# A change to a kernel

A Trainium2 kernel in raw Bass. Each change is traced through the code before it is run; then its result is given, and at the end why.

## The inputs

From the reference program:

~~~python
D_MODEL = 1024
BATCH = 1
SEQ = 256
DEPTH = 2
N_MIXERS = 2
HEAD_DIM = 64
N_Q_HEADS = D_MODEL // HEAD_DIM
N_KV_HEADS = N_Q_HEADS // 4
GQA_GROUP = N_Q_HEADS // N_KV_HEADS
WINDOW = 128
BLOCK = 128
ROT_DIM = HEAD_DIM // 4
ROPE_THETA = 500000.0
LRU_WIDTH = D_MODEL
LRU_BLOCKS = 4
LRU_BLOCK_W = LRU_WIDTH // LRU_BLOCKS
CONV_WIDTH = 4
CONV_LEFT = 2
LRU_C = 8.0
N_EXPERTS = 16
EXPERT_FF = D_MODEL
CAPACITY_FACTOR = 2
LN_EPS = 1e-5
ALPHA = (2 * DEPTH) ** 0.25
BETA = (8 * DEPTH) ** -0.25
N_ATTN_LAYERS = (DEPTH + 1) // 2
N_LRU_LAYERS = DEPTH // 2
GRID_W = 64
CTX_LEN = 256
DEEPNORM_ALPHA = (2 * DEPTH) ** 0.25
DEEPNORM_BETA = (8 * DEPTH) ** -0.25
LN_EPS_2 = 1e-6
N_EVEN = (DEPTH + 1) // 2
N_ODD = DEPTH // 2
GLA_HEADS = 4
GLA_DK = 64
GLA_DV = 128
GLA_QK_W = GLA_HEADS * GLA_DK
GLA_V_W = GLA_HEADS * GLA_DV
GLA_GATE_RANK = 16
GLA_TAU = 16.0
GLA_CHUNK = 64
MLA_HEADS = 8
MLA_NOPE = 64
MLA_ROPE = 32
MLA_V = 64
MLA_Q_RANK = 256
MLA_KV_RANK = 128
Q_BLOCK = 128
def setup_inputs(seed=0):
    out = dict(first_inputs(seed))
    for name, value in second_inputs(seed + 1).items():
        if name != "x":
            out[name + "_2"] = value
    return out
def setup_inputs(seed=0):
    import zlib
    import numpy as np
    out = dict(_drawn_inputs(seed))
    spreads = {}
    factors = {'attn_sink': 8.0,
     'lru_b_rgate': 8.0,
     'lru_b_igate': 8.0,
     'ctx_2': 3.227,
     'ada_b_2': 4.372,
     'gla_b_2': 7.516,
     'gla_norm_g_2': 8.0,
     'mla_q_norm_g_2': 8.0,
     'mla_w_uq_2': 3.756,
     'mla_kv_norm_g_2': 8.0,
     'sgu_b_2': 4.807}
    for name, (base, spread) in spreads.items():
        noise = np.random.default_rng([zlib.crc32(name.encode()), seed]).standard_normal(out[name].shape)
        drawn = base * np.exp(spread * noise) if base else spread * noise
        out[name] = __import__('jax').numpy.asarray(drawn.astype(out[name].dtype))
    for name, factor in factors.items():
        out[name] = (out[name] * factor).astype(out[name].dtype)
    return out
~~~

## The kernel

This version passes the check below. Parts that the changes do not touch are left out, as marked.

~~~python
from contextlib import ExitStack
import numpy as np
import concourse.bass as bass
from concourse import mybir
F32 = mybir.dt.float32
U32 = mybir.dt.uint32
F32R = mybir.dt.float32r
ACT = mybir.ActivationFunctionType
ALU = mybir.AluOpType
AX = mybir.AxisListType
P = 128
D = 1024
S = 256
H = S // P
T = D // P
# ... lines 16 to 19 left out
UNIT = 4096
# ... lines 21 to 37 left out
GH, GK, GV, GR, GCH = 4, 64, 128, 16, 64
# ... lines 39 to 50 left out
NG = 4
# ... lines 52 to 63 left out
ODD_W = (("f", 0), ("sv", 1536), ("su", 1024), ("fg", 512), ("sg", 2048))
CTX_W = {18: ("ctx_kv", C_GK, 512), 20: ("ctx_v_lr", C_GV + 256, 256 + 2 * GR), 22: ("ctx_ckr", C_CKV, CKR)}
# ... lines 66 to 105 left out
    def tell(self, name, *events, by=1):
        self.count[name] = self.count.get(name, 0) + by
        for event in events:
            self.value[event] = (self.sem(name), self.count[name])
        return self.sem(name), by
    def after(self, *event):
        if self.counting:
            return self.value.get(event, (None, 0))
        return self.value[event]
    def now(self, name):
        return self.sem(name), self.count[name]
class Counted:
    def then_inc(self, sem, by):
        return self
# ... lines 120 to 129 left out
    def wait_ge(self, sem, value):
        if self.counting or value <= self.passed.get(id(sem), 0):
            return
        self.passed[id(sem)] = value
        self.engine.wait_ge(sem, value)
# ... lines 135 to 144 left out
        self.bn_stats, self.bn_aggr = pick(engine.bn_stats), pick(engine.bn_aggr)
class ScalarEngine(Engine):
    def bind(self, engine, pick):
        self.copy, self.activation = pick(engine.copy), pick(engine.activation)
# ... lines 149 to 151 left out
class Memory:
    def __init__(self, nc):
        self.nc, self.base, self.at = nc, -(-nc.sbuf_base // 32) * 32, 0
        self.size = (nc.sbuf_top - self.base) // 4
    def place(self, name, at, dims, dt=F32):
        n = int(np.prod(dims))
        assert at + n <= self.size, (name, at + n, self.size)
        handle = self.nc.alloc_sbuf_tensor_at(name, [P, *dims], dt, offset=self.base + 4 * at)
        return handle[tuple(slice(None) for _ in range(len(dims) + 1))]
# ... lines 161 to 197 left out
        at = state["at"] % SLOTS
# ... lines 199 to 222 left out
    for i, (name, _) in enumerate(EVEN_W):
# ... lines 224 to 232 left out
    for name, _ in ODD_W:
# ... lines 234 to 238 left out
class Program:
    def __init__(self, nc, sig, buf, dram, out, rows_dram, counting):
        self.nc, self.sig, self.B, self.d, self.out, self.rows_dram = nc, sig, buf, dram, out, rows_dram
        sig.counting, sig.count = counting, {}
# ... lines 243 to 262 left out
        at = {n: slot for n, slot, _ in self.B.units}
# ... lines 264 to 268 left out
        sig, a = self.sig, self.a
        raw, hi = self.plain(name), self.B.slot_r[self.B.place_of[f"{name}_hi"]]
        before = self.B.before_of[f"{name}_hi"]
# ... lines 272 to 277 left out
    def split_weights_vector(self, name, n=UNIT, rounded_here=False):
        sig, v = self.sig, self.v
        raw, hi = self.plain(name), self.B.slot_r[self.B.place_of[f"{name}_hi"]]
        lo = self.B.slot_r[self.B.place_of[name]]
        if name != "qkv2":
            v.wait_ge(*sig.after("arrived", name))
        if rounded_here and self.B.before_of[f"{name}_hi"] is not None:
            v.wait_ge(*sig.after("free", self.B.before_of[f"{name}_hi"]))
        for i in range(4):
            c = slice(i * n // 4, (i + 1) * n // 4)
            if rounded_here:
                v.tensor_copy(hi[:, c], raw[:, c]).then_inc(*sig.tell("weights_rounded_here", ("rounded", name, i)))
            v.wait_ge(*sig.after("rounded", name, i))
            v.tensor_tensor(lo[:, c], raw[:, c], hi[:, c], ALU.subtract).then_inc(*sig.tell("weights_split", ("weights", name, i)))
    def turn_x_tensor(self, stage, banks):
        sig, pe, x = self.sig, self.pe, self.B.x
        for half in range(H):
# ... lines 295 to 302 left out
        sig, a = self.sig, self.a
# ... lines 304 to 307 left out
    def split_x_vector(self, stage, banks, hi, lo):
        sig, v = self.sig, self.v
        for pair in range(T // 2):
            flat = lambda x: x[:, 2 * pair:2 * pair + 2, :].rearrange("p a b -> p (a b)")
# ... lines 312 to 316 left out
        sig, pe = self.sig, self.pe
        for half in range(H):
# ... lines 319 to 330 left out
        sig, a, d = self.sig, self.a, self.d
        _, gain, bias, i = next(s for s in STAGES if s[0] == stage)
# ... lines 333 to 336 left out
        sig, v, B = self.sig, self.v, self.B
# ... lines 338 to 341 left out
        sig, v, B = self.sig, self.v, self.B
# ... lines 343 to 355 left out
        sig, g, B = self.sig, self.g, self.B
# ... lines 357 to 361 left out
        sig, v, x = self.sig, self.v, self.B.x
        for half in range(H):
# ... lines 364 to 371 left out
        sig, sp, d, B = self.sig, self.sp, self.d, self.B
        sp.dma_start(B.ident, d["k_ident"]).then_inc(*sig.tell("ident_loaded", ("ident",), by=16))
        x_rows = d["x"].rearrange("o (h p) d -> p (o h) d", p=P)
        for half in range(H):
            sp.dma_start(B.x[:, half, :], x_rows[:, half, :]).then_inc(*sig.tell(f"x{half}_loaded", ("x", "input", half), by=16))
        for name, slot, before in B.units:
# ... lines 378 to 392 left out
        for half in range(H):
# ... lines 394 to 397 left out
        sig, sp, d, B = self.sig, self.sp, self.d, self.B
        sp.dma_start(B.window, d["k_window"]).then_inc(*sig.tell("window_loaded", ("window",), by=16))
        for dst, key in ((B.gain, "ln_mix_g"), (B.bias, "ln_mix_b")):
            sp.dma_start(dst, d[key][0].partition_broadcast(P)).then_inc(*sig.tell("first_rows", ("rows", "attention"), by=16))
    def unit_parts(self, name, slot):
# ... lines 403 to 421 left out
        if name.startswith("ctx"):
            _, c0, c = next(w for w in CTX_W.values() if w[0] == name)
# ... lines 424 to 440 left out
    def feature_pair(self, stage, name, w, cols, h, bank, width=P):
        sig, pe = self.sig, self.pe
        for k, c in enumerate(cols):
            for t in range(T):
                pe.wait_ge(*sig.after("weights", name, t // 2))
                pe.wait_ge(*sig.after("features", stage, t // 2))
                last = self.product(bank[0:width, k * S:(k + 1) * S], (w[0][:, t, c:c + width], w[1][:, t, c:c + width]),
                                    (h[0][:, t], h[1][:, t]), start=(t == 0), stop=(t == T - 1))
        return last
    def token_half(self, stage, name, w, c, n, h, half, bank):
        sig, pe = self.sig, self.pe
        rows = slice(half * P, (half + 1) * P)
        for t in range(T):
            pe.wait_ge(*sig.after("weights", name, t // 2))
            pe.wait_ge(*sig.after("features", stage, t // 2))
            last = self.product(bank[:, 0:n], (h[0][:, t, rows], h[1][:, t, rows]), (w[0][:, t, c:c + n], w[1][:, t, c:c + n]),
                                start=(t == 0), stop=(t == T - 1))
        return last
# ... lines 459 to 464 left out
        sig, pe, B, K = self.sig, self.pe, self.B, self.B.bank
# ... lines 466 to 497 left out
        for half in range(H):
# ... lines 499 to 557 left out
    def take_qkv(self, c, half):
        psum = self.B.bank[self.QKV_BANKS[c][half]]
        if c < 2:
            dst = self.B.qkv[:, half, c * 768:c * 768 + 512]
# ... lines 562 to 564 left out
        sig, v, B = self.sig, self.v, self.B
# ... lines 566 to 580 left out
        sig, v, B, K = self.sig, self.v, self.B, self.B.bank
# ... lines 582 to 586 left out
        v.tensor_copy(*self.take_qkv(2, 1)).then_inc(*sig.tell("vector_moved", ("qkv_taken", 2, 1)))
# ... lines 588 to 594 left out
        v.tensor_copy(*self.take_qkv(0, 1)).then_inc(*sig.tell("vector_moved", ("qkv_taken", 0, 1)))
        for c, half in ((2, 0), (2, 1), (0, 0), (0, 1)):
# ... lines 597 to 599 left out
        v.tensor_copy(B.columns, K[6][:, 0:96]).then_inc(*sig.tell("vector_moved", ("columns",)))
        v.wait_ge(*sig.after("qT_turned", 0))
        v.tensor_copy(B.qT[:, 0:2, :].rearrange("p a b -> p (a b)"), K[self.QT_BANKS[0]]).then_inc(*sig.tell("vector_moved", ("qT", 0)))
        v.wait_ge(*sig.after("qkv", 1, 1))
        v.tensor_copy(*self.take_qkv(1, 1)).then_inc(*sig.tell("vector_moved", ("qkv_taken", 1, 1)))
# ... lines 605 to 632 left out
                v.tensor_copy(B.qT[:, 4:6, :].rearrange("p a b -> p (a b)"), K[self.QT_BANKS[2]]).then_inc(*sig.tell("vector_moved", ("qT", 2)))
# ... lines 634 to 636 left out
                v.tensor_copy(B.o[:, i // 2, :], K[self.O_BANKS[i // 2 % 2]][:, 0:S]).then_inc(*sig.tell("vector_moved", ("o", i // 2)))
        self.residual_vector("attention", [K[i] for i in self.OUT_BANKS])
    def attention_scalar(self):
        sig, a, B, K, d = self.sig, self.a, self.B, self.B.bank, self.d
        for dst, src in ((B.sink, d["attn_sink"].rearrange("o h -> (o h)").partition_broadcast(P)), (B.rope, d["k_rope"]),
                         (B.slot_no, d["k_slot"]), (B.router, d["moe_w_router"].rearrange("l (p t) e -> p l t e", t=T))):
# ... lines 643 to 680 left out
    def attention_pool(self):
        sig, g, B, d = self.sig, self.g, self.B, self.d
# ... lines 683 to 688 left out
        for name, key, at in COLUMNS:
            a = d[key]
            names = " ".join(["a", "b", "c"][:len(a.shape) - 1])
            flat = a.rearrange(f"{names} (n k) -> ({names} n) k", k=P)
# ... lines 693 to 695 left out
        for half in range(H):
            self.norm_pool("attention", half)
    def modulation_tensor(self, layer, c):
        sig, pe, B = self.sig, self.pe, self.B
        w = self.plain(f"ada{layer}{c}").rearrange("p (t c) -> p t c", t=T)
        bank = B.bank[6 + c // 4][:, c % 4 * P:c % 4 * P + P]
# ... lines 702 to 707 left out
    def modulation_vector(self, layer):
        sig, v, B = self.sig, self.v, self.B
        v.wait_ge(*sig.after("ada_bias", layer))
        for first in (0, 4):
            n = min(4, NA - first)
            v.wait_ge(*sig.after("modulation_summed", layer, first + n - 1))
            for j in range(PACK):
                part = B.ada_rows[32 * j:32 * j + 2, first:first + n, :]
# ... lines 716 to 718 left out
        sig, g, B = self.sig, self.g, self.B
# ... lines 720 to 725 left out
        sig, g, B = self.sig, self.g, self.B
# ... lines 727 to 736 left out
        sig, v, B = self.sig, self.v, self.B
# ... lines 738 to 749 left out
        sig, pe, B = self.sig, self.pe, self.B
        for _ in range(14):
# ... lines 752 to 779 left out
        for half in range(H):
            tokens(f"v0{half}", "ctx_kv", wk, 256, 256, half)
        yield
        for half in range(H):
# ... lines 784 to 791 left out
        for half in range(H):
# ... lines 793 to 823 left out
        sig, v, B = self.sig, self.v, self.B
        for _ in range(6):
# ... lines 826 to 830 left out
        for _ in range(6):
            yield
        v.wait_ge(*sig.after("ctx_loaded"))
        for half in range(H):
# ... lines 835 to 843 left out
        for half in range(H):
# ... lines 845 to 910 left out
    def side_scalar(self):
        sig, a, B = self.sig, self.a, self.B
        for _ in range(14 + 4):
# ... lines 914 to 936 left out
        for dd in range(2):
            for i in range(2):
# ... lines 939 to 942 left out
                part = B.ctx_sums[:, 1:S + 1] if dd == 0 else B.ctx_sums[:, 0:S]
# ... lines 944 to 953 left out
        sig, g, B, d = self.sig, self.g, self.B, self.d
        self.modulation_store_pool(0)
        for _ in range(7):
# ... lines 957 to 960 left out
        for _ in range(7):
# ... lines 962 to 964 left out
        for _ in range(4 + 5):
# ... lines 966 to 970 left out
        sig, a = self.sig, self.a
        for i, part in enumerate(parts):
# ... lines 973 to 976 left out
        sig, v = self.sig, self.v
# ... lines 978 to 980 left out
        sig, g = self.sig, self.g
# ... lines 982 to 984 left out
        sig, v = self.sig, self.v
        self.rms_vector(f"{who}_latent", ss, KVR)
        v.wait_ge(*sig.after("root_mean", f"{who}_latent"))
        for half in range(H):
# ... lines 989 to 991 left out
        sig, pe, B = self.sig, self.pe, self.B
        pe.wait_ge(*sig.after("latents_scaled", who))
        for half in range(H):
# ... lines 995 to 1003 left out
        pe, B = self.pe, self.B
# ... lines 1005 to 1014 left out
        sig, a = self.sig, self.a
# ... lines 1016 to 1023 left out
        sig, v = self.sig, self.v
# ... lines 1025 to 1029 left out
        sig, pe, B, K = self.sig, self.pe, self.B, self.B.bank
# ... lines 1031 to 1036 left out
        for half in range(H):
            pe.wait_ge(*sig.after("x", BEFORE[stage], half))
        for half in range(H):
# ... lines 1040 to 1046 left out
        for half in range(H):
# ... lines 1048 to 1054 left out
        for half in range(H):
# ... lines 1056 to 1059 left out
        for half in range(H):
# ... lines 1061 to 1076 left out
        for half in range(H):
# ... lines 1078 to 1148 left out
        sig, v, B, K = self.sig, self.v, self.B, self.B.bank
# ... lines 1150 to 1165 left out
        for half in range(H):
# ... lines 1167 to 1173 left out
        for _ in range(CAP // 8):
# ... lines 1175 to 1188 left out
        for half in range(H):
# ... lines 1190 to 1193 left out
        for half in range(H):
# ... lines 1195 to 1200 left out
            v.tensor_copy(B.xs[:, t, :], K[(2, 3, 4, 0, 1)[t % 5]]).then_inc(*sig.tell("vector_moved", ("gathered", stage, t)))
        v.wait_ge(*sig.after("back_turned", stage, 1))
        v.tensor_copy(B.back[:, 2:4, :].rearrange("p a b -> p (a b)"), K[1]).then_inc(*sig.tell("vector_moved", ("back", stage, 1)))
        for half in range(H):
# ... lines 1205 to 1238 left out
        sig, a, B, K = self.sig, self.a, self.B, self.B.bank
# ... lines 1240 to 1245 left out
        for half in range(H):
            a.copy(B.x_high[:, half, :], B.x[:, half, :]).then_inc(*sig.tell("x_high", ("x_high", stage, half)))
        a.wait_ge(*sig.after("top_logit", stage))
        for half in range(H):
# ... lines 1250 to 1279 left out
        for half in range(H):
# ... lines 1281 to 1325 left out
    def recurrent_vector(self):
# ... lines 1327 to 1357 left out
        for pair in range(0, T, 2):
            for j in range(CW):
                for f in (pair, pair + 1):
                    tap = B.padded[:, f, j:j + S]
                    if j == 0:
                        v.wait_ge(*sig.after("lru_input", f // 2))
                        v.tensor_scalar(B.xc[:, f, :], tap, self.column("conv_w", f), self.column("conv_b", f), ALU.mult,
                                        ALU.add).then_inc(*sig.tell("convolved", ("conv", f)))
                    else:
                        v.wait_ge(*sig.after("conv", f))
                        v.scalar_tensor_tensor(B.xc[:, f, :], tap, self.column("conv_w", 8 * j + f), B.xc[:, f, :], ALU.mult,
                                               ALU.add).then_inc(*sig.tell("convolved", ("conv", f)))
        def decays(z):
            for f in range(0, T, 2):
# ... lines 1372 to 1376 left out
                v.scalar_tensor_tensor(B.R[z][:, f:f + 2, :], B.two[k], 1.0, B.R[z][:, f:f + 2, :], ALU.add, ALU.mult).then_inc(
                    *sig.tell("grown", ("grown", z)))
        def scans(z):
# ... lines 1380 to 1387 left out
            for f in range(T):
                v.wait_ge(*sig.after("scan_in", z, f))
                v.tensor_tensor_scan(B.R[z][:, f, back], B.a_buf[z][:, f, back], B.I[z][:, f, back], 0.0, ALU.mult, ALU.add).then_inc(
# ... lines 1391 to 1396 left out
        for f in range(T):
            v.wait_ge(*sig.after("scanned", 1, f))
            v.tensor_tensor(B.R[0][:, f, :], B.R[0][:, f, :], B.R[1][:, f, :], ALU.add).then_inc(*sig.tell("lru_outputs"))
# ... lines 1400 to 1404 left out
    def recurrent_scalar(self):
# ... lines 1406 to 1414 left out
        def inputs(unit, first, job):
            for i in (0, 2):
                a.wait_ge(*sig.after("lru", unit, i))
                f, bank = first + i, K[(4 + job + i // 2) % 8]
                if unit in ("lru2", "lru3"):
                    a.copy(B.padded[:, f:f + 2, 2:S + 2], bank.rearrange("p (a b) -> p a b", a=2)).then_inc(
# ... lines 1421 to 1476 left out
    def modulated_tensor(self, stage, banks):
        sig, pe, B = self.sig, self.pe, self.B
        for half in range(H):
            pe.wait_ge(*sig.after("flat", stage, half))
# ... lines 1481 to 1486 left out
    def modulated_vector(self, stage, banks, slot, hi, lo):
        sig, v, B = self.sig, self.v, self.B
        for half in range(H):
            v.wait_ge(*sig.after("x", BEFORE[stage], half))
            for c in range(2):
                v.bn_stats(B.flat_stats[:, half, 6 * c:6 * c + 6], B.x[:, half, c * 512:(c + 1) * 512]).then_inc(*sig.tell("flat_moments"))
            v.wait_ge(*sig.now("flat_moments"))
            v.bn_aggr(B.flat_mv[:, half, :], B.flat_stats[:, half, :]).then_inc(*sig.tell("flat_moments", ("flat_mean", stage, half)))
        for half in range(H):
            v.wait_ge(*sig.after("flat_mean", stage, half))
            v.tensor_scalar(B.flat_var[:, half:half + 1], B.flat_mv[:, half, 1:2], EPS_SECOND, None, ALU.add).then_inc(
                *sig.tell("flat_variance", ("flat_variance", stage, half)))
        for half in range(H):
            v.wait_ge(*sig.after("flat_deviation", stage, half))
            v.tensor_scalar(B.flat[:, half, :], B.x[:, half, :], B.flat_mv[:, half, 0:1], B.flat_rstd[:, half:half + 1],
                            ALU.subtract, ALU.mult).then_inc(*sig.tell("flat", ("flat", stage, half)))
        v.wait_ge(*sig.after("modulation", 0 if stage == "even" else 1))
        for pair in (0, 2):
            v.wait_ge(*sig.after("flat_turned", stage, pair))
            for t in (2 * pair, 2 * pair + 1):
                v.tensor_scalar(lo[:, t, :], banks[pair][:, (t % 2) * S:(t % 2 + 1) * S], B.mod[:, slot, 1, t:t + 1],
                                B.mod[:, slot, 0, t:t + 1], ALU.mult, ALU.add).then_inc(*sig.tell("modulated", ("modulated", stage, pair)))
# ... lines 1509 to 1513 left out
    def modulated_scalar(self, stage, banks, slot, hi, lo):
        sig, a, B = self.sig, self.a, self.B
        a.wait_ge(*sig.after("modulation", 0 if stage == "even" else 1))
        for pair in (1, 3):
            a.wait_ge(*sig.after("flat_turned", stage, pair))
            for t in (2 * pair, 2 * pair + 1):
                a.activation(lo[:, t, :], banks[pair][:, (t % 2) * S:(t % 2 + 1) * S], ACT.Identity, scale=B.mod[:, slot, 1, t:t + 1],
                             bias=B.mod[:, slot, 0, t:t + 1]).then_inc(*sig.tell("modulated_here", ("modulated", stage, pair)))
        for pair in range(T // 2):
            both = slice(2 * pair, 2 * pair + 2)
            a.wait_ge(*sig.after("modulated", stage, pair))
            a.copy(hi[:, both, :], lo[:, both, :]).then_inc(*sig.tell("h_rounded", ("h_rounded", stage, pair)))
# ... lines 1526 to 1532 left out
    def gated_residual_vector(self, stage, banks, gate, tmp):
        sig, v, x = self.sig, self.v, self.B.x
        v.wait_ge(*sig.after("gate_row", stage))
        for half in range(H):
            for c in range(2):
# ... lines 1538 to 1543 left out
                v.scalar_tensor_tensor(xs, xs, ALPHA, tmp[c], ALU.mult, ALU.add).then_inc(*sig.tell("summed", ("summed", stage, half, c)))
# ... lines 1545 to 1577 left out
    def even_free(self, job):
# ... lines 1579 to 1581 left out
        elif i >= 2:
            pe.wait_ge(*sig.after("modulated", "even", i - 2))
# ... lines 1584 to 1621 left out
    def even_take(self, job):
# ... lines 1623 to 1625 left out
        if job[0:2] in ("cq", "ck"):
            dst = (B.cq if job[0:2] == "cq" else B.ckr)[:, int(job[-1]), :]
# ... lines 1628 to 1630 left out
        dst = {"q": B.qT_gla, "k": B.kT_gla, "gg0": B.ggT[:, 0:2, :], "gg2": B.ggT[:, 2:4, :], "mg0": B.mgT[:, 0:2, :],
               "mg2": B.mgT[:, 2:4, :]}[job]
        return dst.rearrange("p a b -> p (a b)"), bank
    def even_vector(self):
# ... lines 1635 to 1639 left out
        def run(job):
            for j in {"cq": ("cq1",), "ckr": ("ckr1",), "q": ("q",), "v": ("v1",)}.get(job, ()):
                v.wait_ge(*sig.after("even", j))
                if j == "q":
                    v.tensor_scalar(*self.even_take(j), GK ** -0.5, None, ALU.mult).then_inc(*sig.tell("vector_moved", ("even_taken", j)))
                else:
                    v.tensor_copy(*self.even_take(j)).then_inc(*sig.tell("vector_moved", ("even_taken", j)))
        self.even_order("vector", run, self.split_weights_vector, self.linear_vector(), self.latent_vector())
        self.gated_residual_vector("even", [K[i] for i in self.EVEN_OUT], B.even_gate, B.even_tmp)
    def even_scalar(self):
        sig, a, B, K = self.sig, self.a, self.B, self.B.bank
        self.norm_rows_scalar("even")
        for dst, key in ((B.reset, "k_reset"), (B.tri, "k_tri")):
            a.dma_start(dst, self.d[key]).then_inc(*sig.tell("chunk_tables_loaded", ("chunk_tables",), by=16))
# ... lines 1654 to 1657 left out
        def run(job):
            for j in {"lr": ("lr",), "cq": ("cq0",), "ckr": ("ckr0",), "k": ("k",), "v": ("v0",)}.get(job, (job,)):
# ... lines 1660 to 1662 left out
                if j[0:2] in ("gg", "mg"):
                    a.activation(*self.even_take(j), ACT.Silu).then_inc(*sig.tell("scalar_moved", ("even_taken", j)))
                else:
                    a.copy(*self.even_take(j)).then_inc(*sig.tell("scalar_moved", ("even_taken", j)))
# ... lines 1667 to 1673 left out
    def linear_tensor(self):
# ... lines 1675 to 1683 left out
        for dd in range(2):
            for k in range(2):
# ... lines 1686 to 1695 left out
                last.then_inc(*sig.tell("mixed", ("att_product", dd, k)))
# ... lines 1697 to 1704 left out
            last.then_inc(*sig.tell("mixed", ("kend_turned", dd)))
# ... lines 1706 to 1720 left out
        for n, (step, dd) in enumerate(self.LINEAR_STEPS):
# ... lines 1722 to 1728 left out
            last.then_inc(*sig.tell("mixed", ("state_read", dd, step)))
# ... lines 1730 to 1740 left out
            last.then_inc(*sig.tell("mixed", ("state_product", dd, step)))
# ... lines 1742 to 1748 left out
        for half in range(H):
            for pair in range(2):
# ... lines 1751 to 1753 left out
                if half == 1:
                    last.then_inc(*sig.tell("mixed", ("gla_turned", pair)))
    def linear_vector(self):
# ... lines 1757 to 1767 left out
        for dd in range(2):
            for i in range(2):
                back = slice(None) if dd == 0 else slice(None, None, -1)
                v.tensor_tensor_scan(B.bT[:, 2 * dd + i, :][:, back], B.reset[:, dd, :][:, back], B.z_gla[:, 2 * dd + i, :][:, back], 0.0,
                                     ALU.mult, ALU.add).then_inc(*sig.tell("cumulated", ("cumulated",)))
# ... lines 1773 to 1814 left out
        for n, (step, dd) in enumerate(self.LINEAR_STEPS):
# ... lines 1816 to 1823 left out
            for i in range(2):
                for kk in range(2):
                    r = slice(64 * kk, 64 * kk + 64)
                    v.scalar_tensor_tensor(nxt[r, i, kk * GV:(kk + 1) * GV], cur[r, i, kk * GV:(kk + 1) * GV],
                                           B.end[r, dd, i * NCH + c:i * NCH + c + 1],
                                           K[n % 2][r, i * 256 + kk * GV:i * 256 + (kk + 1) * GV], ALU.mult, ALU.add).then_inc(
# ... lines 1830 to 1833 left out
        v.tensor_copy(B.o_gla[:, 1, :], K[3]).then_inc(*sig.tell("vector_moved", ("o_gla", 1)))
# ... lines 1835 to 1839 left out
        for half in range(H):
            for h in range(GH):
                part = B.o_gla[:, half, h * GV:(h + 1) * GV]
                v.tensor_scalar(part, part, B.gla_r[:, GH * half + h:GH * half + h + 1], None, ALU.mult).then_inc(
# ... lines 1844 to 1852 left out
    def linear_scalar(self):
# ... lines 1854 to 1873 left out
        for dd in range(2):
# ... lines 1875 to 1877 left out
            a.copy(B.kend[dd].rearrange("p a b -> p (a b)"), K[(2, 1)[dd]]).then_inc(*sig.tell("scalar_moved", ("kendT", dd)))
# ... lines 1879 to 1882 left out
        a.copy(B.o_gla[:, 0, :], K[2]).then_inc(*sig.tell("scalar_moved", ("o_gla", 0)))
# ... lines 1884 to 1895 left out
    def latent_tensor(self):
# ... lines 1897 to 1936 left out
        for h in range(MH):
            for kind in range(2):
# ... lines 1939 to 1948 left out
                last.then_inc(*sig.tell("mixed", ("latent", n)))
# ... lines 1950 to 1987 left out
    def latent_vector(self):
# ... lines 1989 to 1999 left out
        self.turned_latents_vector(self.beside_bank("lat"), B.latT[:, S:KEYS], B.krT[:, S:KEYS]).then_inc(
            *sig.tell("vector_moved", ("beside_taken", "lat")))
# ... lines 2002 to 2006 left out
        for t in range(KQ):
            v.tensor_scalar(B.cqT[:, t, :], self.beside_bank("cqT")[:, t * S:(t + 1) * S], self.column("q_g", t), None, ALU.mult).then_inc(
                *sig.tell("vector_moved", ("beside_taken", "cqT")))
        yield
        v.wait_ge(*sig.after("beside", "qr1"))
        v.tensor_copy(B.qr[:, 1, :], self.beside_bank("qr1")[:, 0:MH * MR]).then_inc(*sig.tell("vector_moved", ("beside_taken", "qr1")))
# ... lines 2013 to 2016 left out
        for b in range(2):
            v.wait_ge(*sig.after("beside", f"qrT{b}"))
            for i in (0, 2):
                v.tensor_copy(B.qT_lat[MN:MQ, 4 * b + i, :], self.beside_bank(f"qrT{b}")[MR * i:MR * (i + 1), 0:S]).then_inc(
                    *sig.tell("vector_moved", ("beside_taken", f"qrT{b}", 0), ("beside_taken", f"qrT{b}")))
            yield
        yield
        for h in range(MH):
            n = 2 * h
            v.wait_ge(*sig.after("latent", n))
            v.tensor_copy(B.qT_lat[0:MN, h, :], K[4 + n % 4][0:MN, 0:S]).then_inc(
                *sig.tell("vector_moved", ("latent_taken", n), ("heads_lat", h, 0)))
            if h % 2:
                v.wait_ge(*sig.after("latT"))
                v.tensor_copy(B.kT_lat[MN:MQ, h, :], B.krT).then_inc(*sig.tell("vector_moved", ("heads_lat", h, 2)))
            yield
        for kt in (1, 3):
            n = 2 * MH + kt
            v.wait_ge(*sig.after("latent", n))
            v.tensor_copy(B.vals_lat[:, kt, :], K[4 + n % 4]).then_inc(*sig.tell("vector_moved", ("latent_taken", n)))
# ... lines 2037 to 2059 left out
    def latent_scalar(self):
# ... lines 2061 to 2071 left out
        a.copy(B.qr[:, 0, :], self.beside_bank("qr0")[:, 0:MH * MR]).then_inc(*sig.tell("scalar_moved", ("beside_taken", "qr0")))
        yield
        yield
        for b in range(2):
            a.wait_ge(*sig.after("beside", f"qrT{b}"))
            for i in (1, 3):
                a.copy(B.qT_lat[MN:MQ, 4 * b + i, :], self.beside_bank(f"qrT{b}")[MR * i:MR * (i + 1), 0:S]).then_inc(
# ... lines 2079 to 2081 left out
        for h in range(MH):
            n = 2 * h + 1
            a.wait_ge(*sig.after("latent", n))
            a.copy(B.kT_lat[0:MN, h, :], K[4 + n % 4][0:MN, :]).then_inc(
                *sig.tell("scalar_moved", ("latent_taken", n), ("heads_lat", h, 1)))
            if h % 2 == 0:
                a.wait_ge(*sig.after("latT"))
                a.copy(B.kT_lat[MN:MQ, h, :], B.krT).then_inc(*sig.tell("scalar_moved", ("heads_lat", h, 2)))
            yield
        for kt in (0, 2):
            n = 2 * MH + kt
            a.wait_ge(*sig.after("latent", n))
            a.copy(B.vals_lat[:, kt, :], K[4 + n % 4]).then_inc(*sig.tell("scalar_moved", ("latent_taken", n)))
        yield
        for n in range(NB + 4):
# ... lines 2097 to 2102 left out
            if 2 <= n < NB + 2:
# ... lines 2104 to 2108 left out
                a.copy(B.pT_lat[h % 2][:, :, half * P:(half + 1) * P], self.latent_bank("t", i).rearrange("p (a b) -> p a b", a=KT)).then_inc(
# ... lines 2110 to 2115 left out
    def rotate_vector(self, heads, n, tmp, ready0, ready1, name, event):
# ... lines 2117 to 2120 left out
        for half in range(H):
            a, b = heads[:, half, :, 0:MR // 2], heads[:, half, :, MR // 2:MR]
            cos = B.axial[:, half, 0:1, :].to_broadcast([P, n, MR // 2])
            sin = B.axial[:, half, 1:2, :].to_broadcast([P, n, MR // 2])
            v.tensor_tensor(tmp[0], a, cos, ALU.mult).then_inc(*sig.tell("axial_turns"))
            v.tensor_tensor(tmp[1], b, sin, ALU.mult).then_inc(*sig.tell("axial_turns"))
            v.tensor_tensor(tmp[2], a, sin, ALU.mult).then_inc(*sig.tell("axial_turns"))
            v.tensor_tensor(tmp[3], b, cos, ALU.mult).then_inc(*sig.tell("axial_turns"))
            v.wait_ge(*sig.now("axial_turns"))
            v.tensor_tensor(a, tmp[0], tmp[1], ALU.subtract).then_inc(*sig.tell(name))
            v.tensor_tensor(b, tmp[2], tmp[3], ALU.add).then_inc(*sig.tell(name, event(half)))
            v.wait_ge(*sig.now(name))
    def odd_tensor(self):
# ... lines 2134 to 2188 stand in the diff
        self.split_weights_vector("odd_f")
        self.split_weights_vector("odd_sv")
# ... lines 2191 to 2232 stand in the diff
    def odd_scalar(self):
        sig, a, B, K, d = self.sig, self.a, self.B, self.B.bank, self.d
        self.norm_rows_scalar("odd")
        for dst, src in ((B.dft_n, d["k_dft_n"]), (B.dft_c, d["k_dft_c"]), (B.sgu, d["sgu_w_2"][0].rearrange("g t s -> t g s")),
                         (B.sgu_b, d["sgu_b_2"][0].rearrange("g t -> (g t)").partition_broadcast(P))):
            a.dma_start(dst, src).then_inc(*sig.tell("odd_tables_loaded", ("odd_tables",), by=16))
        a.wait_ge(*sig.after("ada_stored", 1))
        a.dma_start(B.odd_gate, self.rows_dram[1][0, 2 * D:3 * D].partition_broadcast(P)).then_inc(
            *sig.tell("gate1_row_loaded", ("gate_row", "odd"), by=16))
        self.modulated_scalar("odd", K, 2, B.h_hi["odd"], B.h_raw["odd"])
        self.split_weights_scalar("odd_f")
        self.split_weights_scalar("odd_sv")
        flat = lambda ap: ap.rearrange("p a b -> p (a b)")
        a.wait_ge(*sig.after("odd", 0))
        a.copy(flat(B.fT[:, 0:2, :]), K[4]).then_inc(*sig.tell("scalar_moved", ("odd_taken", 0)))
# ... lines 2248 to 2269 stand in the diff
        g.wait_ge(*sig.after("v_variance"))
        g.tensor_tensor(B.v_rs, B.v_var, B.minus_half[:, 0:H * NG], ALU.pow).then_inc(*sig.tell("v_deviation", ("v_deviation",)))
        for half in range(H):
            self.norm_pool("odd", half)
    def tensor_program(self):
        side = self.side_tensor()
        self.attention_tensor()
        self.experts_tensor(0, side)
# ... lines 2278 to 2310 left out
def buffers(nc, ctx):
# ... lines 2312 to 2314 left out
    B.ident, B.gain, B.bias = M.take("ident", P), M.take("norm_gain", D), M.take("norm_bias", D)
# ... lines 2316 to 2327 left out
    B.slot.append(M.place("weight_spare", B.spare_at, [UNIT]))
# ... lines 2329 to 2340 left out
    B.sm = [M.place(f"scores{i}", lo_at + i * H * S, [H, S]) for i in range(3)]
    B.o = M.place("attention_out", o_at, [T, S])
# ... lines 2343 to 2345 left out
    B.scale = [M.place(f"scale{i}", lo_at + 3 * H * S + i * H * P, [H, P]) for i in range(2)]
# ... lines 2347 to 2351 left out
    B.x_low = M.place("x_low", xT_at, [H, D], F32R)
    B.back = M.place("back", xT_at, [NE // PACK, S])
# ... lines 2354 to 2358 left out
    B.place, B.gated = M.take("place", H, NE), M.take("gated", H, NE * CAP)
# ... lines 2360 to 2363 left out
    B.ada_rows = M.place("ada_rows", M.at, [NA, P])
# ... lines 2365 to 2382 left out
    B.I = [M.take("i0", T, S), M.place("i1", padded_at, [T, S])]
# ... lines 2384 to 2391 left out
    B.even_tmp = [M.place(f"even_tmp{i}", at + 512 * i, [512]) for i in range(2)]
    at = M.at
    B.vals, B.even_gate = M.take("gla_values", H, GH * GV), M.place("gate0", at, [D])
# ... lines 2395 to 2399 left out
    B.state = [[M.place(f"state{dd}{i}", h_at + 512 * (2 * dd + i), [2, 2 * GV]) for i in range(2)] for dd in range(2)]
    B.att = [M.place(f"att{dd}", h_at + 2048 + 1024 * dd, [4, 2 * P]) for dd in range(2)]
    flat_at = M.at
    B.flat_stats, B.flat_mv = M.take("flat_stats", H, 12), M.take("flat_mv", H, 2)
    B.flat_rstd, B.flat_var, B.flat = M.take("flat_rstd", H), M.take("flat_var", H), M.take("flat", H, D)
# ... lines 2405 to 2420 left out
    B.qr_tmp = [M.take(f"qr_tmp{i}", MH, MR // 2) for i in range(4)]
    assert M.at <= ring + (SLOTS - 2) * UNIT
    B.kT_lat, B.vals_lat = M.take("mla_kT", MH, KEYS), M.take("mla_values", KT, MH * MV)
    B.pr, B.pT_lat = [M.take(f"mla_scores{i}", KEYS) for i in range(3)], [M.take(f"mla_pT{i}", KT, S) for i in range(2)]
    B.lat_neg, B.lat_tot = M.take("mla_neg", NB), M.take("mla_tot", NB)
    assert M.at <= room
    M.at = room
    B.dft_n, B.dft_c = M.take("dft_n", H, 2, S), M.take("dft_c", 2 * P)
# ... lines 2429 to 2439 stand in the diff
    return B
def build(nc, dram, out):
    with ExitStack() as ctx:
        rows_dram = [nc.dram_tensor(f"ada_rows{i}", [2, 3 * D], F32, kind="Internal").ap() for i in range(DEPTH)]
        sig, buf = Signals(nc, ctx), buffers(nc, ctx)
        for counting in (True, False):
            Program(nc, sig, buf, dram, out, rows_dram, counting).build()
_INS = ['x', 'attn_w_qkv', 'attn_w_o', 'attn_sink', 'lru_w_in', 'lru_conv_w', 'lru_conv_b', 'lru_w_rgate', 'lru_b_rgate',
# ... lines 2448 to 2463 left out
~~~

## The check

Each version is built for the chip and then run in the instruction-level simulator with its race detector on. The run must end, and the outputs must be finite and agree with the reference within bounds. A version can fail by a data race, a semaphore race, a deadlock, NaN or inf, wrong values, a read of memory that it has not written, or a refusal by the build. The simulator fills memory that was never written with NaN and refuses most reads of bytes that still belong to an earlier tile.

## Change 1, to the kernel above

~~~diff
--- before.py
+++ after.py
@@ -2134,55 +2134,58 @@
         sig, pe, B, K = self.sig, self.pe, self.B, self.B.bank
         h = B.h_hi["odd"], B.h_lo["odd"]
         self.modulated_tensor("odd", K)
-        job = 0
-        for name, _ in ODD_W:
+        def projection(name):
             w = self.unit(f"odd_{name}")
             for i in range(2):
-                if job >= 8:
-                    pe.wait_ge(*sig.after("odd_taken", job - 8))
-                elif job >= 4:
-                    pe.wait_ge(*sig.after("modulated", "odd", job - 4))
-                bank = K[(4 + job) % 8]
+                job = self.ODD_JOBS.index(f"{name}{i}")
+                pe.wait_ge(*sig.after(*self.ODD_AFTER[job]))
                 if name == "sv":
-                    last = self.token_half("odd", f"odd_{name}", w, 0, 512, h, i, bank)
+                    last = self.token_half("odd", f"odd_{name}", w, 0, 512, h, i, K[self.ODD_BANKS[job]])
                 else:
-                    last = self.feature_pair("odd", f"odd_{name}", w, [2 * i * P, (2 * i + 1) * P], h, bank)
+                    last = self.feature_pair("odd", f"odd_{name}", w, [2 * i * P, (2 * i + 1) * P], h, K[self.ODD_BANKS[job]])
                 last.then_inc(*sig.tell("projected", ("odd", job), ("free", f"odd_{name}"), ("free", f"odd_{name}_hi")))
-                job += 1
+        projection("f")
+        projection("sv")
+        projection("su")
         pe.wait_ge(*sig.after("odd_tables"))
+        for g in range(NG):
+            pe.wait_ge(*sig.after(*(("modulated", "odd", g) if g in (2, 3) else ("odd_taken", g))))
+            for half in range(H):
+                last = pe.matmul(K[self.FC_BANKS[g]][:, half * 2 * P:(half + 1) * 2 * P], B.fT[:, g, half * P:(half + 1) * P], B.dft_c,
+                                 start=True, stop=True)
+            last.then_inc(*sig.tell("mixed", ("fc_product", g)))
         pe.wait_ge(*sig.after("odd_taken", 2))
         for g in range(NG):
             last = pe.transpose(K[6][:, g * P:(g + 1) * P], B.sgu[:, g, :], B.ident)
         last.then_inc(*sig.tell("mixed", ("sgu_turned",)))
-        for n in range(2 * NG):
-            g, bank = n // 2, K[(7 + n) % 8]
-            if n < 7:
-                pe.wait_ge(*sig.after("odd_taken", 3 + n))
-            else:
-                pe.wait_ge(*sig.after("sguT"))
-            if n % 2 == 0:
-                for half in range(H):
-                    last = pe.matmul(bank[:, half * 2 * P:(half + 1) * 2 * P], B.fT[:, g, half * P:(half + 1) * P], B.dft_c,
-                                     start=True, stop=True)
-                last.then_inc(*sig.tell("mixed", ("fc_product", g)))
-            else:
-                pe.wait_ge(*sig.after("fc", g))
-                for j in range(4):
-                    c0 = g * 2 * P + j % 2 * P
-                    last = pe.matmul(bank[:, 0:S], B.fc[:, j // 2, c0:c0 + P], B.dft_n[:, j // 2, j % 2, :], start=(j == 0), stop=(j == 3))
-                last.then_inc(*sig.tell("mixed", ("fr_product", g)))
+        projection("fg")
+        pe.wait_ge(*sig.after("odd_taken", 3))
+        for g in range(NG):
+            pe.wait_ge(*sig.after("fc", g))
+            for j in range(4):
+                c0 = g * 2 * P + j % 2 * P
+                last = pe.matmul(self.fr_place(g), B.fc[:, j // 2, c0:c0 + P], B.dft_n[:, j // 2, j % 2, :], start=(j == 0), stop=(j == 3))
+            last.then_inc(*sig.tell("mixed", ("fr_product", g)))
         pe.wait_ge(*sig.after("sguT"))
         pe.wait_ge(*sig.after("v_normed"))
         for g in range(NG):
-            bank = K[(7 + 2 * NG + g) % 8]
-            pe.wait_ge(*(sig.after("fc", g // 2) if g % 2 == 0 else sig.after("odd_y", g // 2)))
             for half in range(H):
-                last = pe.matmul(bank[:, half * P:(half + 1) * P], B.v_odd[:, half, g * P:(g + 1) * P], B.sguT[:, g, :],
+                last = pe.matmul(self.sgu_place(g)[:, half * P:(half + 1) * P], B.v_odd[:, half, g * P:(g + 1) * P], B.sguT[:, g, :],
                                  start=True, stop=True)
             last.then_inc(*sig.tell("mixed", ("sgu_product", g)))
+        projection("sg")
         self.out_product_tensor("odd", [K[i] for i in self.ODD_OUT], B.yT_odd, lambda j: ("odd_y", j), ("odd_out0", "odd_out1"),
-                                (("fc", 2), ("odd_y", 2), ("fc", 3), ("odd_y", 3)))
-    ODD_OUT = (3, 4, 5, 6)
+                                (("odd_taken", 6), ("odd_taken", 7), ("sgu_sum", 1), ("sgu_sum", 3)))
+    ODD_JOBS = tuple(f"{name}{i}" for name, _ in ODD_W for i in range(2))
+    ODD_BANKS = (4, 5, 6, 7, 0, 1, 0, 1, 4, 5)
+    ODD_AFTER = (("ident",), ("ident",), ("ident",), ("ident",), ("modulated", "odd", 0), ("modulated", "odd", 1),
+                 ("odd_taken", 4), ("odd_taken", 5), ("fc", 0), ("fc", 1))
+    FC_BANKS = (4, 5, 2, 3)
+    ODD_OUT = (0, 1, 3, 6)
+    def fr_place(self, g):
+        return self.B.bank[(7, 2)[g // 2]][:, g % 2 * S:(g % 2 + 1) * S]
+    def sgu_place(self, g):
+        return self.B.bank[(3, 6)[g // 2]][:, g % 2 * S:(g % 2 + 1) * S]
     def odd_vector(self):
         sig, v, B, K = self.sig, self.v, self.B, self.B.bank
         self.modulated_vector("odd", K, 2, B.h_hi["odd"], B.h_raw["odd"])
@@ -2191,42 +2194,47 @@
         v.wait_ge(*sig.after("odd", 1))
         v.tensor_copy(B.fT[:, 2:4, :].rearrange("p a b -> p (a b)"), K[5]).then_inc(*sig.tell("vector_moved", ("odd_taken", 1)))
         self.split_weights_vector("odd_su")
-        self.split_weights_vector("odd_fg")
-        self.split_weights_vector("odd_sg")
-        v.wait_ge(*sig.after("sgu_turned"))
-        v.tensor_copy(B.sguT.rearrange("p a b -> p (a b)"), K[6]).then_inc(*sig.tell("vector_moved", ("sguT",)))
         part = lambda i: B.v_odd[:, i // NG, (i % NG) * P:(i % NG + 1) * P]
-        v.wait_ge(*sig.after("odd_taken", 2))
-        v.wait_ge(*sig.after("odd_taken", 3))
-        for i in range(H * NG):
-            v.bn_stats(B.v_stats[:, i, :], part(i)).then_inc(*sig.tell("v_moments"))
+        for half in range(H):
+            v.wait_ge(*sig.after("odd_taken", 2 + half))
+            for i in range(half * NG, (half + 1) * NG):
+                v.bn_stats(B.v_stats[:, i, :], part(i)).then_inc(*sig.tell("v_moments"))
         v.wait_ge(*sig.now("v_moments"))
         for i in range(H * NG):
             v.bn_aggr(B.v_mv[:, i, :], B.v_stats[:, i, :]).then_inc(*sig.tell("v_moments"))
         v.wait_ge(*sig.now("v_moments"))
         v.tensor_scalar(B.v_var, B.v_mv[:, :, 1], 1.0, EPS_SECOND, ALU.mult, ALU.add).then_inc(*sig.tell("v_variance", ("v_variance",)))
+        self.split_weights_vector("odd_fg")
         v.wait_ge(*sig.after("v_deviation"))
         for i in range(H * NG):
             v.tensor_scalar(part(i), part(i), B.v_mv[:, i, 0:1], B.v_rs[:, i:i + 1], ALU.subtract, ALU.mult).then_inc(
                 *sig.tell("v_normed", ("v_normed",)))
+        for g in (1, 3):
+            v.wait_ge(*sig.after("fc_product", g))
+            v.tensor_copy(B.fc[:, :, g * 2 * P:(g + 1) * 2 * P], K[self.FC_BANKS[g]].rearrange("p (a b) -> p a b", a=H)).then_inc(
+                *sig.tell("vector_moved", ("fc", g)))
+        v.wait_ge(*sig.after("sgu_turned"))
+        v.tensor_copy(B.sguT.rearrange("p a b -> p (a b)"), K[6]).then_inc(*sig.tell("vector_moved", ("sguT",)))
+        self.split_weights_vector("odd_sg")
         for g in range(NG):
-            if g % 2:
-                v.wait_ge(*sig.after("fc_product", g))
-                v.tensor_copy(B.fc[:, :, g * 2 * P:(g + 1) * 2 * P], K[(7 + 2 * g) % 8].rearrange("p (a b) -> p a b", a=H)).then_inc(
-                    *sig.tell("vector_moved", ("fc", g)))
-            v.wait_ge(*sig.after("fr_product", g))
+            v.wait_ge(*sig.after("fr_product", NG - 1))
             v.wait_ge(*sig.after("odd_taken", 6 + g // 2))
-            v.tensor_tensor(B.yT_odd[:, g, :], K[(8 + 2 * g) % 8][:, 0:S], B.fgT[:, g, :], ALU.mult).then_inc(*sig.tell("odd_y", ("odd_y", g)))
+            v.tensor_tensor(B.yT_odd[:, g, :], self.fr_place(g), B.fgT[:, g, :], ALU.mult).then_inc(*sig.tell("odd_y", ("odd_y", g)))
         v.wait_ge(*sig.after("odd_tables"))
         for g in range(NG):
             y = B.yT_odd[:, NG + g, :]
-            v.wait_ge(*sig.after("sgu_product", g))
-            v.tensor_tensor(y.rearrange("p (h t) -> p h t", h=H), K[(7 + 2 * NG + g) % 8][:, 0:S].rearrange("p (h t) -> p h t", h=H),
-                            B.sgu_b[:, g * P:(g + 1) * P].unsqueeze(1).to_broadcast([P, H, P]), ALU.add).then_inc(*sig.tell("sgu_steps"))
-            v.wait_ge(*sig.now("sgu_steps"))
+            v.wait_ge(*sig.after("sgu_product", g | 1))
+            v.tensor_tensor(y.rearrange("p (h t) -> p h t", h=H), self.sgu_place(g).rearrange("p (h t) -> p h t", h=H),
+                            B.sgu_b[:, g * P:(g + 1) * P].unsqueeze(1).to_broadcast([P, H, P]), ALU.add).then_inc(
+                *sig.tell("sgu_steps", ("sgu_sum", g)))
+        for g in range(NG):
+            y = B.yT_odd[:, NG + g, :]
+            v.wait_ge(*sig.after("sgu_sum", g))
             v.wait_ge(*sig.after("odd_taken", 4 + g // 2))
-            v.tensor_tensor(y, y, B.uT[:, g, :], ALU.mult).then_inc(*sig.tell("sgu_steps"))
-            v.wait_ge(*sig.now("sgu_steps"))
+            v.tensor_tensor(y, y, B.uT[:, g, :], ALU.mult).then_inc(*sig.tell("sgu_steps", ("sgu_gelu", g)))
+        for g in range(NG):
+            y = B.yT_odd[:, NG + g, :]
+            v.wait_ge(*sig.after("sgu_gelu", g))
             v.wait_ge(*sig.after("odd_taken", 8 + g // 2))
             v.tensor_tensor(y, y, B.sgT[:, g, :], ALU.mult).then_inc(*sig.tell("odd_y", ("odd_y", NG + g)))
         self.gated_residual_vector("odd", [K[i] for i in self.ODD_OUT], B.odd_gate, B.odd_tmp)
@@ -2248,22 +2256,22 @@
         self.split_weights_scalar("odd_su")
         for job in (2, 3):
             a.wait_ge(*sig.after("odd", job))
-            a.activation(B.v_odd[:, job - 2, :], K[(4 + job) % 8], ACT.Gelu).then_inc(*sig.tell("scalar_moved", ("odd_taken", job)))
+            a.activation(B.v_odd[:, job - 2, :], K[self.ODD_BANKS[job]], ACT.Gelu).then_inc(*sig.tell("scalar_moved", ("odd_taken", job)))
         self.split_weights_scalar("odd_fg")
         for job in (4, 5):
             a.wait_ge(*sig.after("odd", job))
-            a.activation(flat(B.uT[:, 2 * (job - 4):2 * (job - 4) + 2, :]), K[(4 + job) % 8], ACT.Gelu).then_inc(
+            a.activation(flat(B.uT[:, 2 * (job - 4):2 * (job - 4) + 2, :]), K[self.ODD_BANKS[job]], ACT.Gelu).then_inc(
                 *sig.tell("scalar_moved", ("odd_taken", job)))
+        for g in (0, 2):
+            a.wait_ge(*sig.after("fc_product", g))
+            a.copy(B.fc[:, :, g * 2 * P:(g + 1) * 2 * P], K[self.FC_BANKS[g]].rearrange("p (a b) -> p a b", a=H)).then_inc(
+                *sig.tell("scalar_moved", ("fc", g)))
         self.split_weights_scalar("odd_sg")
         for job in (6, 7, 8, 9):
             dst = B.fgT if job < 8 else B.sgT
             a.wait_ge(*sig.after("odd", job))
-            a.activation(flat(dst[:, job % 2 * 2:job % 2 * 2 + 2, :]), K[(4 + job) % 8], ACT.Silu).then_inc(
+            a.activation(flat(dst[:, job % 2 * 2:job % 2 * 2 + 2, :]), K[self.ODD_BANKS[job]], ACT.Silu).then_inc(
                 *sig.tell("scalar_moved", ("odd_taken", job)))
-        for g in range(0, NG, 2):
-            a.wait_ge(*sig.after("fc_product", g))
-            a.copy(B.fc[:, :, g * 2 * P:(g + 1) * 2 * P], K[(7 + 2 * g) % 8].rearrange("p (a b) -> p a b", a=H)).then_inc(
-                *sig.tell("scalar_moved", ("fc", g)))
     def odd_pool(self):
         sig, g, B = self.sig, self.g, self.B
         self.modulated_pool("odd")
@@ -2429,11 +2437,10 @@
     B.sgu, B.sgu_b, B.odd_gate = M.take("sgu", NG, P), M.take("sgu_b", NG * P), M.take("gate1", D)
     B.odd_tmp, B.sguT = [M.take(f"odd_tmp{i}", 512) for i in range(2)], M.take("sguT", NG, P)
     _, B.h_hi["odd"] = M.take_both("odd_h_hi", T, S)
-    fc_at = M.at
     B.h_raw["odd"], B.h_lo["odd"] = M.take_both("odd_h", T, S)
-    B.fc = M.place("fc", fc_at, [H, 2 * NG * P])
     B.fT, B.fgT, B.uT, B.sgT = (M.take(n, NG, S) for n in ("fT", "fgT", "uT", "sgT"))
     B.v_odd, B.yT_odd = M.take("v_tokens", H, NG * P), M.take("odd_yT", T, S)
+    B.fc = M.place("fc", M.at - T * S, [H, 2 * NG * P])
     B.v_stats, B.v_mv = M.take("v_stats", H * NG, 6), M.take("v_mv", H * NG, 2)
     B.v_rs, B.v_var = M.take("v_rs", H * NG), M.take("v_var", H * NG)
     assert M.at <= M.size
~~~

### Trace

1. Hunks in order.
 - Tensor: `projection(name)` replaces the running `job`. Banks come from `ODD_BANKS`, waits from `ODD_AFTER`. New order: f, sv, su, fc products, sgu transposes, fg, fr products, sgu products, sg, out.
 - Tables and helpers: `FC_BANKS` (4,5,2,3), `ODD_OUT` (0,1,3,6), `fr_place` (banks 7, 2), `sgu_place` (banks 3, 6), and four new out-product waits.
 - Vector: statistics move before the fg split; normalisation, `fc` copies 1 and 3, and `sguT` precede the sg split. All y0..3 wait for `fr_product` 3. The sgu chain becomes three loops with events `sgu_sum` and `sgu_gelu`.
 - Scalar: `fc` copies 0 and 2 move ahead of the sg split.
 - Buffers: `fc` moves from `odd_h` to `M.at - T * S`.

2. Names. `ODD_JOBS` is f0,f1,sv0,sv1,su0,su1,fg0,fg1,sg0,sg1, so `index` gives 0..9. The class-level generator uses only the global `ODD_W` and `range`. `("ident",)` is told by `sig.tell("ident_loaded", ("ident",), by=16)`, so the lookup succeeds. The helpers return 256-column slices of a bank. Each matmul result stays in one bank, and each vector instruction has one PSUM input. Nothing is refused here.

3. Projection banks, first trips. Jobs 0..3 use banks 4,5,6,7, as `(4 + job) % 8` gave, and formerly had no bank wait at all. Job 4 goes to bank 0 after `modulated` 0, job 5 to bank 1 after `modulated` 1, again as before. Jobs 6 and 7 reuse banks 0 and 1: does anything still read them? The readers are the Gelu copies of jobs 4 and 5, and the waits are `odd_taken` 4 and 5. Ordered.

4. fc products. g=0 writes bank 4 after `odd_taken` 0, which also supplies `fT[:,0:2]`. g=1 writes bank 5 after `odd_taken` 1, which supplies `fT[:,2:4]`. g=2 and 3 write banks 2 and 3 after `modulated` 2 and 3; the PE queue has already passed `odd_taken` 1, so `fT` is there too. Two `start=True` products share a bank on disjoint 256-column halves. The second clears has_written bits, but the Trainium skill's PSUM page says data is not cleared, and the first half accumulates nothing later.

5. sgu transposes write bank 6 after `odd_taken` 2, whose reader took job 2 from bank 6. `odd_tables` is waited on before, so `B.sgu` and `dft_c` have landed.

6. fr products. g=0 and 1 go to bank 7, last read for job 3; `odd_taken` 3 is waited on. g=2 and 3 go to bank 2, where `fc_product` 2 lies: could it be overwritten before the scalar copy? `pe.wait_ge(*sig.after("fc", g))` with g=2 precedes the first write, so that is closed. Each group ends (`j == 3`) before its neighbour's start clears the bank's bits, so no accumulation is broken. Vector reads neither bank until `fr_product` 3, so no PE write meets a vector read.

7. sgu products. g=0,1 use bank 3, whose fc content was copied before `("fc", 3)`, passed in the fr loop. g=2,3 use bank 6, copied before `sguT`. `v_normed` resolves to its eighth tell, the counting pass having recorded it. Vector reads g=0 only after `sgu_product` 0|1 = 1, when PE has left bank 3; for g=2 it waits for product 3. No bank conflict remains.

8. sg jobs 8 and 9 write banks 4 and 5 after `("fc", 0)` and `("fc", 1)`, whose copies read `K[4]` and `K[5]`. The old silu readers follow `ODD_BANKS[job]`, so writer and reader agree.

9. Out banks: the old pairs were 3 with fc 2, 4 with y2, 5 with fc 3, 6 with y3, so the tuple runs parallel to `ODD_OUT`. New: bank 0 with `odd_taken` 6, bank 1 with 7, bank 3 with `sgu_sum` 1, bank 6 with `sgu_sum` 3. These are precisely the last readers. `sgu_sum` 1 is a later count than `sgu_sum` 0 on one vector queue, and the Trainium skill states that VectorE is strict FIFO.

10. The `fc` alias. `fc` holds 2 x 1024 = 2048 words; `yT_odd` holds 8 x 256 = 2048 and is the last thing taken before the place, so the two coincide exactly. Does a y write destroy `fc` still in use? y0 waits for `fr_product` 3, issued after all 16 fr matmuls; TensorE matmuls complete in program order by the skill. Every `fc` writer precedes a waited `("fc", g)` on PE, so both the scalar and vector writes are ordered before y0. y4..7 come later on the same vector queue. PE reads `yT_odd` through `odd_y` j, after the last writer of each slice. The old alias with `odd_h` is gone, so the late fg and sg projections still find intact low parts in `h_lo`. This matters: fc copies now do not wait for those projections, and the move makes that safe.

11. Vector chain. Statistics for half 0 wait for `odd_taken` 2, for half 1 for 3; `v_moments` is awaited before each dependent stage. Normalisation waits for `v_deviation`, after Pool took `v_variance`. In the y chain, sum → `sgu_sum` g → uT product → `sgu_gelu` g → sgT product all carry waits, with `odd_taken` 4, 5 and 8, 9 for the operands. The removed `sig.now("sgu_steps")` waits are replaced by event waits.

12. Deadlock. Scalar: su rounding, jobs 2,3, fg rounding, jobs 4,5, fc 0,2, sg rounding, jobs 6..9. Vector: su split, statistics (needs jobs 2,3), fg split (needs fg rounding), normalise, fc 1,3, sguT, sg split, y. PE reaches the fc products needing only f, sv, su. The fg projection needs the fg split and `odd_taken` 4,5, none of which needs fg output. Could sg rounding wait for `free` of fg? Even so, PE does the fg projection with no sg input. fr needs fc 0..3, given by scalar before sg rounding and by vector before the sg split. sgu needs `sguT` and `v_normed`, both before the sg split. y0 needs `odd_taken` 6,7 only; the sgT loop needs sg, whose weights vector split earlier. No cycle. Ring assignments are left out, but the projection order of units is unchanged.

13. Weighing. The riskiest new access is y0 written over `fc`; `v.wait_ge(*sig.after("fr_product", NG - 1))` closes it. Next is `fr_product` 2 into bank 2, closed by `("fc", 2)`. No fault is found; the unseen parts include the interior of `out_product_tensor` and the slot table. The forecast is that the version passes.

Verdict before the run: it passes the check (chance of passing: 88 in 100).

### Result

The version passed the check. It also gave the right result on a Trainium2 chip.

## Why change 1 passed

A near version failed with a data race:

~~~text
RaceCondition: Single-core race (core 0)
WRITE(fc_260) without proper synchronization with prior op READ(odd_h_rounded_258) which is PE instruction #4655, but this WRITE is only synchronized with PE instructions through #4643.
Prior Instruction I-6171 :  PE Matmult out=[dt.float32@bank0_set:[[512, 128], [1, 256]]] in=[dt.float32r@odd_h_rounded_258_set:[[2048, 128], [1, 256]], dt.float32r@weight_ring3_rounded_78_set:[[4096, 128], [1, 128]]] start_tensor_calc=False stop_tensor_calc=False tile_size=(128, 128) tile_position=(0, 0) 
[cut]
~~~

From that version to this one:

~~~diff
--- before.py
+++ after.py
@@ -2218,5 +2218,5 @@
         self.split_weights_vector("odd_sg")
         for g in range(NG):
-            v.wait_ge(*sig.after("fr_product", g))
+            v.wait_ge(*sig.after("fr_product", NG - 1))
             v.wait_ge(*sig.after("odd_taken", 6 + g // 2))
             v.tensor_tensor(B.yT_odd[:, g, :], self.fr_place(g), B.fgT[:, g, :], ALU.mult).then_inc(*sig.tell("odd_y", ("odd_y", g)))
@@ -2224,5 +2224,5 @@
         for g in range(NG):
             y = B.yT_odd[:, NG + g, :]
-            v.wait_ge(*sig.after("sgu_product", g))
+            v.wait_ge(*sig.after("sgu_product", g | 1))
             v.tensor_tensor(y.rearrange("p (h t) -> p h t", h=H), self.sgu_place(g).rearrange("p (h t) -> p h t", h=H),
                             B.sgu_b[:, g * P:(g + 1) * P].unsqueeze(1).to_broadcast([P, H, P]), ALU.add).then_inc(
@@ -2438,9 +2438,8 @@
     B.odd_tmp, B.sguT = [M.take(f"odd_tmp{i}", 512) for i in range(2)], M.take("sguT", NG, P)
     _, B.h_hi["odd"] = M.take_both("odd_h_hi", T, S)
-    fc_at = M.at
     B.h_raw["odd"], B.h_lo["odd"] = M.take_both("odd_h", T, S)
-    B.fc = M.place("fc", fc_at, [H, 2 * NG * P])
     B.fT, B.fgT, B.uT, B.sgT = (M.take(n, NG, S) for n in ("fT", "fgT", "uT", "sgT"))
     B.v_odd, B.yT_odd = M.take("v_tokens", H, NG * P), M.take("odd_yT", T, S)
+    B.fc = M.place("fc", M.at - T * S, [H, 2 * NG * P])
     B.v_stats, B.v_mv = M.take("v_stats", H * NG, 6), M.take("v_mv", H * NG, 2)
     B.v_rs, B.v_var = M.take("v_rs", H * NG), M.take("v_var", H * NG)
~~~

The easiest place to break is the storage of `fc`. The new order issues `projection("fg")` and `projection("sg")` after the `fc_product` matmuls. Scalar and vector copy into `B.fc` on a wait for `fc_product` alone. Those two projections still read `h[1]`, the `odd_h` rounded view. The near version placed `fc` at `fc_at`, the start of `odd_h`. Its message names `WRITE(fc_260)` against the PE `READ(odd_h_rounded_258)` #4655, while the write is ordered only through #4643. The output `bank0_set` with 256 moving columns and 128 weight columns makes that read likely job 6, fg0; the cut text does not name the job or the writing engine.

`B.fc = M.place("fc", M.at - T * S, [H, 2 * NG * P])` keeps this right: 2 x 1024 = 2048 words lie exactly on `yT_odd`, 8 x 256 = 2048, and clear of `odd_h`. The new alias needs its own guard. `v.wait_ge(*sig.after("fr_product", NG - 1))` puts every read of `fc` before y0 is written. For the bytes alone the near version's `g` would also do: y0..y3 each cover words 256g to 256g + 255, the first half of `fc` for group g, which only `fr_product` g reads, and y4..7 come after the wait for `fr_product` 3. What `NG - 1` adds is that vector does not read bank 7 or 2 while PE writes the other half of it (that pairing not run).

The third difference, `g | 1`, keeps vector out of a bank while PE writes its other half. The PSUM skill page gives the bank x quadrant rule; that fault alone was not run. That a read must be ordered before an overwrite is the rule of the message.

The trace in hindsight. Step 10 decided it: it found the exact overlay of `fc` on `yT_odd`, the wait that closes it, and why `odd_h` must stay intact for the late projections. Steps 6 and 7 rightly closed the bank hazards. Step 12 has two false counts. "y0 needs `odd_taken` 6,7 only": y0 waits for `fr_product` 3 and `odd_taken` 6, since 6 + 0 // 2 = 6; 7 is first waited on at g = 2. "needing only f, sv, su": the fc products also wait for `odd_tables`, `modulated` 2 and 3, and `odd_taken` 0 and 1. Neither makes a cycle. Ring slots and the inside of `out_product_tensor` rested on left-out lines; the run settles both for this version.

To carry over. When a reordering makes a producer write earlier, list every later reader of the bytes its buffer shares. When the buffer is moved to a new overlay, check that each write of the new neighbour waits for the last read of the bytes it covers, and check the PSUM banks separately.
